# A change to a kernel

A Trainium2 kernel in raw Bass. Each change is traced through the code before it is run; then its result is given, and at the end why.

## The inputs

From the reference program:

~~~python
D_MODEL = 1024
BATCH = 1
SEQ = 512
DEPTH = 2
GRID_W = 64
CTX_LEN = 256
N_EVEN = (DEPTH + 1) // 2
N_ODD = DEPTH // 2
RMS_EPS = 1e-6
POOL_WIDTH = D_MODEL // 2
POOL_WINDOWS = (2, 4, 8, 16)
POOL_GROUP = POOL_WIDTH // len(POOL_WINDOWS)
HG_WIDTH = D_MODEL // 2
HG_HEAD_DIM = 128
HG_HEADS = HG_WIDTH // HG_HEAD_DIM
HG_CHUNK = 64
AB_IN = POOL_WIDTH + 5 * HG_WIDTH
AB_MIX = POOL_WIDTH + HG_WIDTH
ATT_HEAD_DIM = 128
ATT_HEADS = D_MODEL // ATT_HEAD_DIM
ATT_KV_HEADS = 2
ATT_GROUP = ATT_HEADS // ATT_KV_HEADS
ATT_IN = (ATT_HEADS + 2 * ATT_KV_HEADS) * ATT_HEAD_DIM
Q_BLOCK = 128
ROPE_THETA = 10000.0
FFN_HIDDEN = ((8 * D_MODEL + 3 * 256 - 1) // (3 * 256)) * 256
F32 = jnp.float32
N_A_LAYERS = DEPTH // 2
N_B_LAYERS = DEPTH - N_A_LAYERS
GATED_NORM_EPS = 1e-5
SSM_EXPAND = 2
SSM_D_INNER = SSM_EXPAND * D_MODEL
SSM_HEAD_DIM = 64
SSM_N_HEADS = SSM_D_INNER // SSM_HEAD_DIM
SSM_N_GROUPS = 8
SSM_D_STATE = 128
SSM_CONV = 4
SSM_CHUNK = 128
FFN_DIM = 2816
def setup_inputs(seed=0):
    out = dict(first_inputs(seed))
    for name, value in second_inputs(seed + 1).items():
        if name != "x":
            out[name + "_2"] = value
    return out
def setup_inputs(seed=0):
    import zlib
    import numpy as np
    out = dict(_drawn_inputs(seed))
    spreads = {}
    factors = {'norm_g': 2.796,
     'hg_lower': 8.0,
     'hg_onorm_g': 8.0,
     'att_qnorm_g': 8.0,
     'att_knorm_g': 8.0,
     'a_norm_2': 4.427,
     'ssm_conv_b_2': 4.906,
     'ssm_d_2': 200.0,
     'ssm_norm_2': 6.759,
     'kv_norm_2': 8.0,
     'b_norm_2': 8.0,
     'ffn_norm_2': 6.104}
    for name, (base, spread) in spreads.items():
        noise = np.random.default_rng([zlib.crc32(name.encode()), seed]).standard_normal(out[name].shape)
        drawn = base * np.exp(spread * noise) if base else spread * noise
        out[name] = __import__('jax').numpy.asarray(drawn.astype(out[name].dtype))
    for name, factor in factors.items():
        out[name] = (out[name] * factor).astype(out[name].dtype)
    return out
~~~

## The kernel

This version passes the check below. Parts that the changes do not touch are left out, as marked.

~~~python
import numpy as np
import concourse.bass as bass
from concourse import mybir
from contextlib import ExitStack
P = 128
D = 1024
ND = D // P
TL, TC = 512, 256
TA = TL + TC
HID = 2816
NH = HID // P
EPS = 1e-6
# ... lines 13 to 42 left out
def upto(taken, n, seed=0):
    return taken[0], taken[1] + n + seed
class Counts:
    def __init__(self, make):
        self.make, self.sems, self.at = make, {}, {}
# ... lines 48 to 53 left out
def build(nc, xT, ctxT, cvec, vecs, cst, ada0n, ada0, ada1, w_ab_in, w_ab_out, w_pool, w_f0u, w_f0d, w_att_in, w_att_out,
# ... lines 55 to 58 left out
    with ctx:
# ... lines 60 to 69 left out
        K = 1024
# ... lines 71 to 77 left out
        w_raw = [seq(f"w_raw{i}", [P, KC, P]) for i in range(RAW)]
        w_hi = [seq(f"w_hi{i}", [P, KC, P], f32r) for i in range(SPL)]
        w_lo = [seq(f"w_lo{i}", [P, KC, P], f32r) for i in range(SPL)]
        x = seq("x", [P, ND, TL])
        vec = seq("vec", [P, NVEC])
# ... lines 83 to 85 left out
        mods = [seq(f"mods{l}", [P, 2, 48]) for l in range(2)]
        gains = [seq(f"gains{l}", [P, 2, 4, ND]) for l in range(2)]
        epsv = seq("epsv", [P, 4])
        small = seq("small", [P, 64])
        rstd = seq("rstd", [P, TL])
        o_xc = o
        xc = seq("xc", [P, ND, TC])
        A0 = 0
        two = [ctx.enter_context(nc.psum_tensor(f"two{i}", [P, 1024], f32)) for i in range(4)]
        ps = [two[i // 2][:, 512 * (i % 2):512 * (i % 2) + 512] for i in range(8)]
# ... lines 96 to 101 left out
        def arena(name, shape, off, dt=f32):
            t = at(name, shape, A0 + off, dt)
            assert made[name][1] <= A0 + ARENA, name
            return t
        h_hi = arena("h_hi", [P, ND, TL], 0, f32r)
        h_lo = arena("h_lo", [P, ND, TL], 16 * K, f32r)
# ... lines 108 to 113 left out
        c_hi = arena("c_hi", [P, ND, TC], 32 * K, f32r)
        c_lo = arena("c_lo", [P, ND, TC], 40 * K, f32r)
        cnt = Counts(lambda n: ctx.enter_context(nc.semaphore(n)))
        raw_ready = [cnt.take(f"raw_ready{i}", 0)[0] for i in range(RAW)]
        split_done = cnt.take("split_done", 0)[0]
        hi_done = cnt.take("hi_done", 0)[0]
# ... lines 120 to 123 left out
        waited = cnt.take("waited", 0)[0]
# ... lines 125 to 127 left out
        def astep(ins):
            steps["act"] += 1
            ins.then_inc(act_step, 1)
            nc.scalar.wait_ge(act_step, steps["act"])
        def vstep(ins):
            steps["dve"] += 1
            ins.then_inc(dve_step, 1)
            nc.vector.wait_ge(dve_step, steps["dve"])
# ... lines 136 to 140 left out
        progress = {"chunk": 0, "tile": 0, "phase_in": 0}
        phases = []
        class Phase:
            def __init__(self):
                phases.append(self)
            def sp(self, sp): pass
            def pool(self, pool): pass
            def act(self, act): pass
            def dve(self, dve): pass
# ... lines 150 to 156 left out
        third = (arena("third_hi", [P, 8, P], 132 * K, f32r), arena("third_lo", [P, 8, P], 136 * K, f32r))
        fourth = (arena("fourth_hi", [P, 8, P], 128 * K, f32r), arena("fourth_lo", [P, 8, P], 140 * K, f32r))
# ... lines 159 to 167 left out
            def act(self, act, i, q): pass
            def dve(self, dve, i, q): pass
            def pe(self, pe, i, n): pass
            def pe_between(self, pe, i, n, part, k): pass
# ... lines 172 to 179 stand in the diff
                self.third, self.first_after, self.quad = third, first_after, len(own) == RAW - SPL + 1
                self.seam_peel = tuple(sorted({1, 2, *peel})) if self.quad else None
                self.side, self.gate_ctx, self.early, self.free_k = side or Side(), gate_ctx, early, free_k
                self.spl = 2 * SPL if hi_act else SPL
# ... lines 184 to 187 left out
                self.chunk0, self.tile0 = progress["chunk"], progress["tile"]
                progress["chunk"] += tiles * parts
# ... lines 190 to 215 left out
            def pool(self, pool):
                def turn(i, a):
                    seam = self.quad and isinstance(i, int)
                    for at_, j in enumerate((*range(SPL, RAW), *range(SPL)) if seam and i == 0 else range(RAW)):
                        s = j % self.spl
                        c = self.chunk0 // RAW
                        pool.wait_ge(raw_ready[j], 16 * (c + i + 1))
# ... lines 223 to 233 left out
                            pool.wait_ge(chunk_done, self.chunk0 + n + 1)
# ... lines 235 to 241 stand in the diff
                            pool.wait_ge(*self.own_after)
                        if seam and n == RAW:
                            pool.wait_ge(*self.gate_k(self.kt - 1))
                        nc.gpsimd.tensor_tensor(lo[:, 0:self.kt], w_raw[j][:, 0:self.kt], hi[:, 0:self.kt].bitcast(f32), ALU.subtract).then_inc(split_done, 1)
                self.loops(pool, turn, self.seam_peel if self.quad else self.pe_peel if self.third else None)
            def split(self, i, j):
# ... lines 248 to 382 left out
                self.chunk0, self.tile0 = progress["chunk"], progress["tile"]
# ... lines 384 to 496 left out
            def dve(self, dve):
                for t in range(ND):
                    self.tail.dve(self, dve, t)
                    self.side.dve(dve, t, 0)
                self.tail.dve_end(dve)
        class SquareSum:
            def __init__(self, t=TL, acc=None, bufs=None, bank=6, name="sq", between=(), so_far=None):
                self.n, self.bank, self.between, self.so_far = t, bank, between, so_far
                self.acc, self.bufs = wk[0] if acc is None else acc, wk[2:4] if bufs is None else bufs
                self.sq_ready, self.sq_added, self.sq_summed = cnt.take(f"{name}_ready", ND), cnt.take(f"{name}_added", ND - 2), cnt.take(f"{name}_summed", 1)
                self.done = upto(self.sq_summed, 1)
# ... lines 508 to 531 left out
            def __init__(self):
                self.sum = SquareSum()
                self.rstd_ready = cnt.take("rstd_ready", 1)
                self.done = upto(self.rstd_ready, 1)
            def dve(self, g, dve, t):
                self.sum.dve(dve, t)
                dve.wait_ge(*g.tile_done(t))
                nc.vector.tensor_tensor(x[:, t], x[:, t], g.out(t), ALU.add).then_inc(mm_free, 1)
            def act(self, g, act, t):
                if t == 0:
                    nc.scalar.preload_act_table_set(LN_EXP)
                act.wait_ge(*g.tile_read(t))
                self.sum.act(act, t, x[:, t])
# ... lines 545 to 559 left out
            def tile_ready(self, k):
                return self.product.tile_read(k)
            def rest(self, g, dve, k):
                dve.wait_ge(*upto(self.hi, k + 1))
                nc.vector.tensor_tensor(h_lo[:, k], g.out(k), h_hi[:, k].bitcast(f32), ALU.subtract).then_inc(mm_free, 1)
# ... lines 565 to 590 left out
        x_sum2 = arena("x_sum2", [P, TL], 144 * K)
# ... lines 592 to 609 left out
            def tile_ready(self, k):
                return upto(self.lo, k + 1)
# ... lines 612 to 752 left out
            def __init__(self, gain, next_gain, shift):
                super().__init__(gain, next_gain, shift)
                self.csum = SquareSum(TC, csq[2], csq, 7, "csq")
                self.c_rstd = cnt.take("c_rstd", 1)
# ... lines 757 to 797 left out
            def dve(self, g, dve, t):
                self.sum.dve(dve, t)
# ... lines 800 to 807 left out
        class Rms(Phase):
# ... lines 809 to 816 left out
            def act(self, act):
# ... lines 818 to 824 left out
                act.wait_ge(s, b + self.nt)
                astep(nc.scalar.activation(self.dst[:, 0:self.t], ps[6][:, 0:self.t], ACT.Ln, scale=1.0 / self.count,
                                           bias=epsv[:, self.eps:self.eps + 1]))
                sig(nc.scalar, nc.scalar.activation(self.dst[:, 0:self.t], self.dst[:, 0:self.t], ACT.Exp, scale=-0.5), self.rstd_ready)
            def pe(self, pe):
                for k in range(self.nt):
                    pe.wait_ge(self.sq_ready[0], self.sq_ready[1] + k + 1)
# ... lines 832 to 840 stand in the diff
                self.scaled, self.hi_ready, self.lo_ready = cnt.take("scaled", nt), cnt.take("h_hi_ready", nt), cnt.take("h_lo_ready", nt)
                self.done = (self.lo_ready[0], self.lo_ready[1] + nt)
            def tile_ready(self, k):
                return (self.lo_ready[0], self.lo_ready[1] + k + 1)
            def dve(self, dve):
                dve.wait_ge(*self.rms.done)
                if self.gate:
                    dve.wait_ge(*self.gate)
                for k in range(self.nt + 1):
# ... lines 850 to 852 left out
                    if k >= 1:
                        q = k - 1
                        dve.wait_ge(self.hi_ready[0], self.hi_ready[1] + q + 1)
                        src, hi = self.bufs[q % 2][:, 0:self.t], self.hi(q).bitcast(f32)
                        if self.shift:
                            ins = nc.vector.scalar_tensor_tensor(self.lo(q), src, self.shift(q), hi, ALU.add, ALU.subtract)
                        else:
                            ins = nc.vector.tensor_tensor(self.lo(q), src, hi, ALU.subtract)
                        sig(nc.vector, ins, self.lo_ready)
            def act(self, act):
                for k in range(self.nt):
# ... lines 864 to 871 stand in the diff
                self.x, self.y, self.nt, self.t, self.gain, self.rms, self.gate = xt, yt, nt, t, gain, rms, gate
                self.scaled, self.added = cnt.take("y_scaled", nt), cnt.take("x_added", nt)
            def ready(self, k):
                return (self.added[0], self.added[1] + k + 1)
            def dve(self, dve):
                dve.wait_ge(*(self.rms.done if self.rms else self.gate))
# ... lines 878 to 892 left out
            def __init__(self, name, off):
                self.raw = [arena(f"{name}_raw{i}", [P, D], off + 4 * K * i) for i in range(2)]
                self.c = arena(f"{name}_c", [P, 2, D], off + 8 * K)
                self.junk = [arena(f"{name}_junk{i}", [P, D], off + (16 + 4 * i) * K) for i in range(2)]
        class AdaC(Phase):
            def __init__(self, bufs, gate):
                super().__init__()
                self.bufs, self.gate = bufs, gate
                self.c_in, self.c_ready = cnt.take("c_in", 32), cnt.take("c_ready", 1)
# ... lines 902 to 906 left out
            def act(self, act):
                act.wait_ge(*upto(self.c_in, 32))
                sig(nc.scalar, nc.scalar.activation(self.bufs.c[:, :], self.bufs.c[:, :], ACT.Silu), self.c_ready)
            def dve(self, dve):
                dve.wait_ge(*upto(self.c_ready, 1))
        class AdaRows:
            def __init__(self, w, layer, bufs):
                self.w, self.layer, self.bufs, self.m0, self.col = w, layer, bufs, 32 * layer, 16 - 16 * layer
# ... lines 915 to 924 left out
            def __init__(self, rows, first, per, until):
                self.rows, self.first, self.per, self.until = rows, first, per, until
# ... lines 927 to 931 left out
            def dve(self, dve, i, a, part=0, parts=1):
                if a < self.until:
                    for q in range(part * self.per // parts, (part + 1) * self.per // parts):
                        self.rows.chunk(dve, self.first + self.per * i + q, (self.rows.m0 + self.first) // 2 + (self.per // 2) * i + q // 2, q % 2)
# ... lines 936 to 938 left out
        class RowsSide(Side):
# ... lines 940 to 956 left out
            def sp(self, sp, i, j):
                if i == 0 and j == 3:
                    sp.wait_ge(*upto(self.tail.rstd_ready, 1))
                    for v in range(2):
                        sp.dma_start(row_c[:, v], cvec[v:v + 1, :].to_broadcast([P, D])).then_inc(self.c_in[0], 16)
# ... lines 962 to 967 left out
            def act_first(self, act):
# ... lines 969 to 971 left out
                ins.then_inc(self.c_ready[0], 1)
            def add_ctx(self, dve, k0):
                dve.wait_ge(*upto(self.tail.c_rstd, 1))
                for k in range(k0, k0 + 5):
                    if k < k0 + 4:
                        nc.vector.scalar_tensor_tensor(wk[2 + k % 2][:, 0:TC], yc[:, k], gains[0][:, 1, 1, k:k + 1], rstd_y[:], ALU.mult, ALU.mult).then_inc(self.scaled[0], 1)
                    if k > k0:
                        dve.wait_ge(*upto(self.scaled, k))
                        sig(nc.vector, nc.vector.tensor_tensor(xc[:, k - 1], xc[:, k - 1], wk[2 + (k - 1) % 2][:, 0:TC], ALU.add), self.added)
            def dve(self, dve, i, q):
# ... lines 982 to 989 stand in the diff
                        if n:
                            dve.wait_ge(*upto(self.used, 2 * n - 1))
                        nc.vector.scalar_tensor_tensor(row_junk[:], raw[:], 1.0, two[2][:], ALU.mult, ALU.mult,
                                                       accum_out=mods[1][:, 0, n:n + 1]).then_inc(self.used[0], 1)
                        nc.vector.scalar_tensor_tensor(raw[:], raw[:], 1.0, two[3][:], ALU.mult, ALU.mult,
                                                       accum_out=mods[1][:, 1, n:n + 1]).then_inc(self.used[0], 1)
# ... lines 996 to 999 left out
        class CtxNormSide(Side):
# ... lines 1001 to 1005 left out
            def act(self, act, t, q):
                if t == 0:
                    nc.scalar.activation(ch_sq[:, :, :], xc[:, :, :], ACT.Square, scale=1.0 / 32).then_inc(self.sq[0], 1)
# ... lines 1009 to 1089 left out
        class CtxChainSide(Side):
# ... lines 1091 to 1113 left out
            def act(self, act, i, n):
                if (i, n) == (0, 1):
                    act.wait_ge(*upto(self.added, ND))
                    nc.scalar.activation(ch_sq[:, :, :], xc[:, :, :], ACT.Square, scale=1.0 / 32).then_inc(self.sq[0], 1)
                    nc.scalar.preload_act_table_set(LN_EXP)
                if (i, n) == (0, 3):
                    act.wait_ge(*upto(self.sum, 1))
                    astep(nc.scalar.activation(rstd_c[:], ps[6][:, 0:TC], ACT.Ln, bias=epsv[:, 0:1]))
                    nc.scalar.activation(rstd_c[:], rstd_c[:], ACT.Exp, scale=-0.5).then_inc(self.c_rstd[0], 1)
                if (i, n) in ((1, 0), (1, 1)):
                    for k in range(4 * n, 4 * n + 4):
                        act.wait_ge(*upto(self.norm, k + 1))
                        nc.scalar.activation(c_hi[:, k], wk[k % 2][:, 0:TC], ACT.Identity, bias=self.shift(k)).then_inc(self.hi[0], 1)
            def pe(self, pe, i, n):
                if (i, n) == (0, 2):
                    pe.wait_ge(*upto(self.sq, 1))
                    for k in range(ND):
# ... lines 1131 to 1245 stand in the diff
                    last = nc.vector.tensor_tensor(sums[:, v], ps[4][:, 0:32].rearrange("p (n v) -> p v n", v=2)[:, v], V("ada_b", 0, 16), ALU.add)
                vstep(last)
                for v in range(2):
# ... lines 1249 to 1254 stand in the diff
                self.layer, self.a, self.b, self.gates, self.gate = layer, a, b, gates, gate
# ... lines 1256 to 1272 left out
        LAT, CTX = slice(TC, TA), slice(0, TC)
# ... lines 1274 to 1299 left out
            def __init__(self):
                super().__init__()
                self.val = loaded(2)
                self.diff, self.lb = cnt.take("lb_diff", 1), cnt.take("lb_ready", 1)
# ... lines 1304 to 1308 left out
            def dve(self, dve):
                sig(nc.vector, nc.vector.tensor_tensor(small[:, 24:32], V("hg_lower", 0, 8), V("hg_lower", 8, 8), ALU.subtract), self.diff)
                dve.wait_ge(self.lb[0], self.lb[1] + 1)
                vstep(nc.vector.tensor_scalar(omlv, lbv, -1.0, 1.0, ALU.mult, ALU.add))
            def act(self, act):
                act.wait_ge(self.diff[0], self.diff[1] + 1)
                sig(nc.scalar, nc.scalar.activation(lbv, small[:, 24:32], ACT.Sigmoid), self.lb)
        class Windows:
            def __init__(self, edges):
                self.edges = edges
                self.ready = cnt.take("pool_y", 4)
# ... lines 1320 to 1360 left out
        class FirstHead(Side):
            def __init__(self, start):
                self.start = start
# ... lines 1364 to 1370 stand in the diff
                    hg.diagonal(pe, 0)
            def pe_between(self, pe, i, n, part, k):
                at_ = ((1, 0, 6), (1, 1, 5), (2, 0, 2), (2, 0, 6), (2, 1, 4), (3, 0, 1), (3, 0, 6))
                if isinstance(i, int) and i == 5 and (n, part, k) in at_:
# ... lines 1375 to 1722 left out
                def rest(t):
                    dve.wait_ge(*upto(self.mix_hi, t + 1))
                    nc.vector.tensor_tensor(mix_lo[4 + t][:], z[:, 11 + 4 * t], mix_hi[4 + t][:].bitcast(f32), ALU.subtract).then_inc(self.mix_lo[0], 1)
# ... lines 1726 to 1805 left out
            def __init__(self, t, hi_buf, lo_buf):
                self.t, self.hi_buf, self.lo_buf = t, hi_buf, lo_buf
                self.silu, self.gated, self.hi = cnt.take("silu_ready", NH), cnt.take("swiglu_gated", NH), cnt.take("hid_hi_ready", NH)
# ... lines 1809 to 1954 left out
            def __init__(self, gate):
                super().__init__()
                self.gate, self.val = gate, loaded(2)
# ... lines 1958 to 1998 left out
            def __init__(self, gain):
                self.gain, self.free = gain, cnt.take("h_free", ND - 1)
                self.scaled, self.hi, self.lo = cnt.take("x_scaled", ND), cnt.take("h_hi_ready", ND), cnt.take("h_lo_ready", ND)
            def tile_ready(self, k):
                return upto(self.lo, k + 1)
# ... lines 2004 to 2153 left out
                        nc.vector.tensor_tensor(self.heads[h]["lo"], ps[6 + h % 2][:], self.heads[h]["hi"].bitcast(f32), ALU.subtract).then_inc(self.lo[0], 1)
# ... lines 2155 to 2183 left out
        o2_hi = [arena(f"o2_hi{h}", [P, TL], (56 + 2 * h) * K, f32r) for h in range(8)]
        o2_lo = [arena(f"o2_lo{h}", [P, TL], (72 + 2 * h) * K, f32r) for h in range(8)]
# ... lines 2186 to 2291 left out
                def rest(h):
                    dve.wait_ge(*upto(self.hi, h + 1))
                    nc.vector.tensor_tensor(o2_lo[h][:], d_out[h % 2][:], o2_hi[h][:].bitcast(f32), ALU.subtract).then_inc(self.lo[0], 1)
# ... lines 2295 to 2369 left out
            def __init__(self, tail):
                self.tail, self.scaled = tail, cnt.take("scaled", 32)
                self.first, self.tap, self.out = cnt.take("conv_first", 32), cnt.take("conv_tap", 2 * 32), cnt.take("conv_out", 32)
# ... lines 2373 to 2543 left out
        class Ssd(Phase):
# ... lines 2545 to 2547 left out
                self.w_z, self.chunk0, self.tile0 = product.w, progress["chunk"], progress["tile"]
# ... lines 2549 to 2766 left out
                def rounded(g):
                    for t in range(2):
                        act.wait_ge(*upto(self.scaled, 2 * g + t + 1))
                        nc.scalar.copy(ssm_hi[2 * g + t][:], s_out[t][:]).then_inc(self.hi[0], 1)
# ... lines 2771 to 2798 left out
            def dve(self, dve):
# ... lines 2800 to 2824 left out
                def rest(g):
                    for t in range(2):
                        dve.wait_ge(*upto(self.hi, 2 * g + t + 1))
                        nc.vector.tensor_tensor(ssm_lo[2 * g + t][:], s_out[t][:], ssm_hi[2 * g + t][:].bitcast(f32), ALU.subtract).then_inc(self.lo[0], 1)
# ... lines 2829 to 2861 left out
                for g in range(NG):
# ... lines 2863 to 2883 left out
                    for k in range(4):
                        if k == 2 and g + 1 < NG:
                            gates(g)
                        for t in range(2):
# ... lines 2888 to 2897 left out
                            elif k == 2:
                                ins = nc.vector.scalar_tensor_tensor(e, x_, vec[:, a + 2 * g + t:a + 2 * g + t + 1], e, ALU.mult, ALU.add)
                            else:
                                dve.wait_ge(*upto(self.z_gated, 2 * g + t + 1))
                                ins = nc.vector.tensor_tensor(x_, e, z_gate[(2 * g + t) % 4][:], ALU.mult)
# ... lines 2903 to 2907 left out
            def __init__(self, layer, tail):
                self.layer, self.tail, self.scaled = layer, tail, cnt.take("scaled", 2 * NH)
                self.first, self.tap = cnt.take("conv_first", 2 * NH), cnt.take("conv_tap", 4 * NH)
                self.silu, self.gated, self.hi = cnt.take("silu_ready", NH), cnt.take("swiglu_gated", NH), cnt.take("hid_hi_ready", NH)
# ... lines 2912 to 2950 left out
            def __init__(self):
                super().__init__()
# ... lines 2953 to 2964 left out
            def act(self, act):
                act.sem_inc(mm_free, NBANK)
                act.wait_ge(const_in, 32)
                act.wait_ge(dve_step, 1)
# ... lines 2969 to 2974 left out
        class Store(Phase):
            def __init__(self, rms):
                super().__init__()
                self.rms, self.scaled = rms, cnt.take("out_scaled", ND)
            def dve(self, dve):
                dve.wait_ge(*self.rms.done)
                for k in range(ND):
                    sig(nc.vector, nc.vector.scalar_tensor_tensor(y[:, k], x[:, k], V("final_norm", k), rstd[:], ALU.mult, ALU.mult), self.scaled)
# ... lines 2983 to 2988 left out
        xt, xct = lambda k: x[:, k], lambda k: xc[:, k]
        yt, yct = lambda k: y[:, k], lambda k: yc[:, k]
        hhi, hlo = lambda k: h_hi[:, k], lambda k: h_lo[:, k]
# ... lines 2992 to 2995 left out
        gain = lambda v, q, l=0: lambda k: gains[l][:, v, q, k:k + 1]
        shift = lambda v, q, l=0: lambda k: mods[l][:, v, 24 * q + k:24 * q + k + 1]
        vgain = lambda name, i=0: lambda k: V(name, i + k)
# ... lines 2999 to 3005 stand in the diff
        AdaC(ada_bufs0, None)
# ... lines 3007 to 3009 left out
        def first_mixer_dve(g, dve, i, a):
# ... lines 3011 to 3013 left out
                wins.dve(g, dve, a - 4)
# ... lines 3015 to 3021 stand in the diff
        gm = OutGemm(w_ab_out, 1, 8, lambda k: (mix_hi[k][:, LAT], mix_lo[k][:, LAT]), tail, ctx_rhs=lambda k: (mix_hi[k][:, CTX], mix_lo[k][:, CTX]),
                     k_gate=lambda k: upto(hg.pool_lo, 4) if k < 4 else upto(hg.mix_lo, k - 3), banks=(0, 1, 4), ctx_banks=(2, 3, 5), led=2, third=third, third_free=upto(hg.o_ready, HEADS - 1))
        hg.product = gm
        def product(tail, g):
            tail.product = g
            return g
        def ffn_add(up, down, ap, evac, tail, early=None, first_after=0):
            g = Gemm(up, 2 * NH, 1, 8, hrhs, evac_act=evac.act, evac_dve=evac.dve, gate_k=ap and ap.tile_ready, table=ACT.Silu, early=early,
                     own=(third, fourth, fifth) if ap else (), own_after=ap and ap.total_begun, first_after=first_after)
            return product(tail, OutGemm(down, 2, KC, lambda k: (hid_hi[:, k], hid_lo[:, k]), tail, banks=(4, 5, 7, 3),
                                         k_gate=lambda k: (mm_free, NBANK + g.tile0 + 2 * k + 2), bank_gate=g.all_read))
        rows1 = RowsSide(ada1, tail)
        sw = Swiglu(TL, hid_hi, hid_lo)
        gu = Gemm(w_f0u, 2 * NH, 1, 8, hrhs, evac_act=sw.act, evac_dve=sw.dve, gate_k=tail.tile_ready, table=ACT.Silu, side=rows1, peel=tuple(range(1, 11)),
                  own=(third, fourth0, fifth), own_after=tail.total_begun)
        tail = YTail(y, TL, ps[7])
        cn = CtxNormSide(gain(1, 2), shift(1, 1))
        gm = OutGemm(w_f0d, 2, KC, lambda k: (hid_hi[:, k], hid_lo[:, k]), tail, gate=rows1.done,
                     k_gate=lambda k: (mm_free, NBANK + gu.tile0 + 2 * k + 2), bank_gate=(mm_free, NBANK + gu.tile0 + 42), side=cn)
# ... lines 3041 to 3046 left out
        gm = OutGemm(w_f0d, 2, KC, lambda k: (hidc_hi[:, k], hidc_lo[:, k]), tail, gate=guc.all_read, t=TC, hi_act=True)
# ... lines 3048 to 3062 left out
        gm = Gemm(w_att_in, 12, 1, 8, lambda k: (h_hi[:, k], h_lat_lo[:, k]), ctx_rhs=crhs, ctx_from=8, evac_act=z1_evac, peel=(1, 2), gate=lat.done,
                  side=hs, gate_ctx=cc.done)
        hs.product = gm
        rp = Rope(hs)
        tk = Tokens([(z1[:, 10 + v, c * P:(c + 1) * P], v1[:, v * 6 + c]) for v in range(2) for c in range(6)], gm.all_read, inside=True)
        at_ = at1 = Attention([dict(q=(q_hi[h], z1_lo[:, h, 0:TL]), k=(k_hi[h // 4], z1_lo[:, 8 + h // 4]),
                              values=[v1[:, (h // 4) * 6 + c] for c in range(6)],
                              hi=o1_hi[h][:], lo=o1_lo[h][:]) for h in range(8)], rp, tk)
        r = SeamTail(gain(0, 1, 1), gain(0, 2, 1), shift(0, 1, 1), so_far=(1, 2, 3))
        gm = OutGemm(w_att_out, 1, 8, lambda k: (o1_hi[k][:], o1_lo[k][:]), r, k_gate=lambda k: upto(at1.lo, k + 1), after={1: rp.done})
        ap, r = r, SeamTail(gain(0, 3, 1), vgain("a_norm"), so_far=(1, 2, 0))
        gm = ffn_add(w_f1u, w_f1d, ap, Swiglu(TL, hid_hi, hid_lo), r)
        sc = SsmConv(r)
        dt = DtSide(at_.done)
        gm = Gemm(w_ssm, 32, 1, 8, hrhs, evac_act=sc.act, evac_dve=sc.dve, peel=(1, 2, 3, 4, 5, 6, 7), gate_k=r.tile_ready, table=ACT.Silu, side=dt, own=(third, fourth, fifth))
        s = Ssd(gm, sc.out, dt)
        r = AddGainTail(vgain("ffn_norm"), p_acc, p_sq)
        gm = product(r, OutGemm(w_ssm_out, 2, 8, lambda k: (ssm_hi[k][:], ssm_lo[k][:]), r, gate=upto(s.prev, 4 * NG), bank_gate=s.y_tile(NG - 1, 1),
# ... lines 3081 to 3083 left out
        def conv_ffn(layer, up, down, before, r, first_after=0):
# ... lines 3085 to 3090 left out
        gm = Gemm(w_kv, 12, 1, 8, hrhs, evac_act=re.act, evac_dve=re.dve, peel=(1, 2), early=r, side=ng, free_k=ng.free[0])
        ng.last_read = (chunk_done, gm.tile(2, 3))
        re = RopeEvac(q2, 24, tuple(range(8, 24)), rt.val, 24, r)
        tk = TokenSide([(kv[:, 6 + v, c * P:(c + 1) * P], v2[:, v * 4 + c]) for v in range(6) for c in range(4)])
# ... lines 3095 to 3101 stand in the diff
        SEEDS = [(cnt.sems[n], v) for n, v in (("ada_used", 4),) if n in cnt.sems]
        block = ctx.enter_context(nc.Block())
# ... lines 3104 to 3225 left out
~~~

## The check

Each version is built for the chip and then run in the instruction-level simulator with its race detector on. The run must end, and the outputs must be finite and agree with the reference within bounds. A version can fail by a data race, a semaphore race, a deadlock, NaN or inf, wrong values, a read of memory that it has not written, or a refusal by the build. The simulator fills memory that was never written with NaN and refuses most reads of bytes that still belong to an earlier tile.

## Change 1, to the kernel above

~~~diff
--- before.py
+++ after.py
@@ -172,8 +172,9 @@
         class Gemm(Phase):
             def __init__(self, w, tiles, parts, kt, rhs, t=TL, ctx_rhs=None, ctx_from=0, evac_act=None, evac_dve=None,
                          peel=(), gate=None, gate_k=None, gate_c=None, rows=None, table=None, hi_act=False, side=None, gate_ctx=None,
-                         early=None, free_k=None, third=None, first_after=0, own=(), own_after=None, ctx_pairs=False, preloaded=0):
+                         early=None, free_k=None, third=None, first_after=0, own=(), own_after=None, ctx_pairs=False, preloaded=0, rounded=0):
                 super().__init__()
+                self.rounded = rounded
                 self.preloaded = preloaded
                 self.ctx_pairs = ctx_pairs
                 self.own, self.own_after = own, own_after
@@ -235,7 +236,7 @@
                         else:
                             pool.wait_ge(chunk_done, self.chunk0 + (n - 1 if i else SPL))
                         pool.sem_inc(waited, 1)
-                        if not self.hi_act or a == 0:
+                        if (not self.hi_act or a == 0) and not (isinstance(i, int) and n < self.rounded):
                             nc.gpsimd.tensor_scalar(hi[:, 0:self.kt], w_raw[j][:, 0:self.kt], 1.0, 1.0, ALU.mult, ALU.mult).then_inc(hi_done, 1)
                         pool.wait_ge(hi_done, self.chunk0 + RAW * i + at_ + 1)
                         if seam and n == SPL - 1 and self.own_after:
@@ -832,9 +833,8 @@
                     nc.tensor.matmul(ps[6][:, 0:self.t], ones[:], self.bufs[k % 2][:, 0:self.t], start=k == 0,
                                      stop=k == self.nt - 1).then_inc(self.sq_summed[0], 1)
         class Apply(Phase):
-            def __init__(self, src, nt, t, gain, shift, hi, lo, rms, gate=None, by=None, bufs=None, inside=None):
+            def __init__(self, src, nt, t, gain, shift, hi, lo, rms, gate=None, by=None, bufs=None):
                 super().__init__()
-                self.inside = inside or {}
                 self.by, self.bufs = rstd if by is None else by, bufs or wk
                 self.src, self.nt, self.t, self.gain, self.shift, self.hi, self.lo = src, nt, t, gain, shift, hi, lo
                 self.rms, self.gate = rms, gate
@@ -864,8 +864,6 @@
                     act.wait_ge(self.scaled[0], self.scaled[1] + k + 1)
                     bias = self.shift(k) if self.shift else 0.0
                     sig(nc.scalar, nc.scalar.activation(self.hi(k), self.bufs[k % 2][:, 0:self.t], ACT.Identity, bias=bias), self.hi_ready)
-                    if k in self.inside:
-                        self.inside[k](act)
         class Residual(Phase):
             def __init__(self, xt, yt, nt, t, gain, rms, gate=None):
                 super().__init__()
@@ -982,8 +980,9 @@
                 if isinstance(i, int) and i == 0:
                     self.add_ctx(dve, 4 * q)
                     if q == 0:
-                        dve.wait_ge(*upto(self.c_ready, 1))
-                for p in (3 * i, 3 * i + 1) if q == 0 else (3 * i + 2,):
+                        return
+                    dve.wait_ge(*upto(self.c_ready, 1))
+                for p in (0, 1) if i == 0 else (3 * i - 1, 3 * i) if q == 0 else (3 * i + 1,):
                     for j in range(2 if p < 24 else 0):
                         n, raw = 2 * p + j, row_raw[2 * (p % 2) + j]
                         dve.wait_ge(*upto(self.row_in[2 * (p % 2) + j], 16 * (p // 2 + 1)))
@@ -1131,115 +1130,127 @@
                         last = nc.tensor.matmul(ps[6][:, 0:TC], ones[:], ch_sq[:, k], start=k == 0, stop=k == ND - 1)
                     last.then_inc(self.sum[0], 1)
         ada_n = [arena(f"ada_n{k}", [P, 2 * D], (48 + 8 * k if k < 6 else 64 + 8 * k) * K) for k in range(ND)]
-        ada_lo = [arena(f"ada_lo{k}", [P, 2 * D], (48 + 8 * k if k < 6 else 64 + 8 * k) * K, f32r) for k in range(ND)]
-        ada_hi = [arena(f"ada_hi{i}", [P, 512], (24 + 2 * i if i < 4 else 132 + 2 * i) * K, f32r) for i in range(6)]
+        SPLIT_ROWS = (4, 6)
+        ada_lo = {k: arena(f"ada_lo{k}", [P, 2 * D], (48 + 8 * k if k < 6 else 64 + 8 * k) * K, f32r) for k in SPLIT_ROWS}
+        ada_hi = {k: arena(f"ada_hi{k}", [P, 2 * D], (24 if k == 4 else 96) * K, f32r) for k in SPLIT_ROWS}
         ada_row = arena("ada_row", [4, 2 * D], 32 * K)
         x_sq = arena("x_sq", [P, ND, TL], 0)
         xc_sq = arena("xc_sq", [P, ND, TC], 48 * K)
-        c_silu = arena("c_silu", [P, ND, 2], 40 * K)
+        c_full = arena("c_full", [P, ND, 4], 40 * K)
         c_four = arena("c_four", [P, ND, 4], 40 * K + 256, f32r)
+        x_norm = arena("x_norm", [P, ND, TL], 104 * K)
         row_pair = small[0:4, 0:2]
         class Start(Phase):
             def __init__(self, w):
                 super().__init__()
                 self.w = w
+                n = 4 * len(SPLIT_ROWS)
                 self.w_in = [cnt.take(f"row_in{k}", 16) for k in range(ND)]
                 self.x_in, self.xc_in = cnt.take("x_in", 16), cnt.take("xc_in", 16)
-                self.c_hi, self.c_ready, self.sq, self.xc_squared = cnt.take("c_ready", 1), cnt.take("st_c", 2), cnt.take("st_sq", 2), cnt.take("c_sq", 1)
-                self.hi, self.lo, self.used = cnt.take("hg_mix_hi", 4 * ND), cnt.take("hg_mix_lo", 4 * ND), cnt.take("row_used", 4 * ND)
+                self.c_hi, self.c_ready, self.sq, self.xc_squared = cnt.take("c_ready", 1), cnt.take("st_c", 3), cnt.take("st_sq", 2), cnt.take("c_sq", 4)
+                self.hi, self.lo = cnt.take("hg_mix_hi", n), cnt.take("hg_mix_lo", n)
                 self.folded, self.c_folded = cnt.take("st_folded", 1), cnt.take("lc_folded", 3)
                 self.summed, self.c_summed = cnt.take("st_sums", 1), cnt.take("c_sum", 1)
-                self.copied, self.dve_copied, self.turned = cnt.take("st_copied", 2), cnt.take("turned_copied", 2), cnt.take("st_turned", 1)
+                self.in_ps, self.copied, self.turned = cnt.take("st_rows", 4), cnt.take("st_copied", 4), cnt.take("st_turned", 1)
                 self.mods, self.rstd, self.rstd_c = cnt.take("st_mods", 1), cnt.take("rstd_ready", 1), cnt.take("c_rstd", 1)
                 self.done = upto(self.rstd, 1)
             def sp(self, sp):
-                def chunk(j):
-                    sp.dma_start(w_raw[j][:, 0:8], self.w[j:j + 1].rearrange("o p k f -> (o p) k f")).then_inc(raw_ready[j], 16)
                 for k in range(ND):
                     if k == 3:
                         sp.dma_start(x[:, :, :], xT.rearrange("(k p) t -> p k t", p=P)).then_inc(self.x_in[0], 16)
-                    if k == ND - 1:
-                        chunk(0)
                     sp.dma_start(ada_n[k][:], ada0n[k:k + 1].rearrange("o p f -> (o p) f")).then_inc(self.w_in[k][0], 16)
-                chunk(1)
+                for j in range(2):
+                    sp.dma_start(w_raw[j][:, 0:8], self.w[j:j + 1].rearrange("o p k f -> (o p) k f")).then_inc(raw_ready[j], 16)
                 sp.dma_start(xc[:, :, :], ctxT.rearrange("(k p) t -> p k t", p=P)).then_inc(self.xc_in[0], 16)
+            def piece(self, k, q):
+                return 4 * SPLIT_ROWS.index(k) + q + 1
             def pe(self, pe):
-                pe.wait_ge(*upto(self.c_ready, 2))
-                def turn(q):
-                    pe.wait_ge(*(upto(self.copied, q + 1) if q < 2 else upto(self.dve_copied, q - 1)))
-                    for n in range(4 * q, 4 * q + 4):
-                        last = nc.tensor.matmul(ps[4][:, 2 * n:2 * n + 2], ada_row[:, n * P:(n + 1) * P], row_pair, start=n == 0, stop=True, skip_group_check=True)
-                    return last
+                pe.wait_ge(*upto(self.c_ready, 3))
                 for k in range(ND):
+                    split = k in SPLIT_ROWS
+                    if not split:
+                        pe.wait_ge(*upto(self.w_in[k], 16))
                     for q in range(4):
-                        p, cols = 4 * k + q, slice(512 * q, 512 * q + 512)
-                        pe.wait_ge(*upto(self.hi, p + 1))
-                        nc.tensor.matmul(ps[q][0:4, :], c_four[:, k], ada_hi[p % 6][:], start=k == 0, stop=False)
-                        pe.wait_ge(*upto(self.lo, p + 1))
-                        nc.tensor.matmul(ps[q][0:4, :], c_four[:, k], ada_lo[k][:, cols], start=False, stop=k == ND - 1).then_inc(self.used[0], 1)
-                    if k == 5:
+                        cols = slice(512 * q, 512 * q + 512)
+                        if split:
+                            pe.wait_ge(*upto(self.hi, self.piece(k, q)))
+                            nc.tensor.matmul(ps[q][0:4, :], c_four[:, k], ada_hi[k][:, cols], start=False, stop=False)
+                            pe.wait_ge(*upto(self.lo, self.piece(k, q)))
+                            nc.tensor.matmul(ps[q][0:4, :], c_four[:, k], ada_lo[k][:, cols], start=False, stop=False)
+                        else:
+                            last = nc.tensor.matmul(ps[q][0:4, :], c_full[:, k], ada_n[k][:, cols], start=k == 0, stop=k == ND - 1)
+                            if k == ND - 1:
+                                last.then_inc(self.in_ps[0], 1)
+                    if k == 4:
                         pe.wait_ge(*upto(self.folded, 1))
                         nc.tensor.matmul(ps[6][:], ones[:], x_sq[:, 0], start=True, stop=True).then_inc(self.summed[0], 1)
                 for q in range(4):
-                    last = turn(q)
+                    pe.wait_ge(*upto(self.copied, q + 1))
+                    for n in range(4 * q, 4 * q + 4):
+                        last = nc.tensor.matmul(ps[4][:, 2 * n:2 * n + 2], ada_row[:, n * P:(n + 1) * P], row_pair, start=n == 0, stop=True, skip_group_check=True)
                 last.then_inc(self.turned[0], 1)
             def ctx_sum(self, pe):
                 pe.wait_ge(*upto(self.c_folded, 3))
                 nc.tensor.matmul(ps[7][:, 0:TC], ones[:], xc_sq[:, 0], start=True, stop=True).then_inc(self.c_summed[0], 1)
             def pool_fold(self, pool):
-                pool.wait_ge(*upto(self.xc_squared, 1))
+                pool.wait_ge(*upto(self.xc_squared, 4))
                 for i, n in enumerate((4, 2, 1)):
                     nc.gpsimd.tensor_tensor(xc_sq[:, 0:n], xc_sq[:, 0:n], xc_sq[:, n:2 * n], ALU.add).then_inc(self.c_folded[0], 1)
                     pool.wait_ge(*upto(self.c_folded, i + 1))
+            def ctx_square(self, act, i):
+                act.wait_ge(*upto(self.xc_in, 16))
+                nc.scalar.activation(xc_sq[:, 2 * i:2 * i + 2], xc[:, 2 * i:2 * i + 2], ACT.Square, scale=1.0 / 32).then_inc(self.xc_squared[0], 1)
             def ctx_rstd(self, act):
                 act.wait_ge(*upto(self.c_summed, 1))
                 astep(nc.scalar.activation(ps[7][:, 0:TC], ps[7][:, 0:TC], ACT.Ln, bias=epsv[:, 0:1]))
                 nc.scalar.activation(ps[7][:, 0:TC], ps[7][:, 0:TC], ACT.Exp, scale=-0.5).then_inc(self.rstd_c[0], 1)
             def act(self, act):
                 a, w = VEC["c"]
-                astep(nc.scalar.activation(c_silu[:, :, :].rearrange("p k v -> p (k v)"), vec[:, a:a + w], ACT.Silu))
-                nc.scalar.copy(c_four[:, :, 0:2], c_silu[:, :, :]).then_inc(self.c_hi[0], 1)
+                act.wait_ge(*upto(self.c_ready, 1))
+                astep(nc.scalar.activation(c_full[:, :, 0:2], vec[:, a:a + w].rearrange("p (k v) -> p k v", v=2), ACT.Silu))
+                nc.scalar.copy(c_four[:, :, 0:2], c_full[:, :, 0:2]).then_inc(self.c_hi[0], 1)
                 nc.scalar.preload_act_table_set(LN_EXP)
                 def rounded(k):
                     act.wait_ge(*upto(self.w_in[k], 16))
                     for q in range(4):
-                        p = 4 * k + q
-                        if p >= 6:
-                            act.wait_ge(*upto(self.used, p - 5))
-                        nc.scalar.copy(ada_hi[p % 6][:], ada_n[k][:, 512 * q:512 * q + 512]).then_inc(self.hi[0], 1)
-                for k in range(ND):
-                    rounded(k)
-                    if k == 2:
-                        act.wait_ge(*upto(self.x_in, 16))
-                        for i in range(2):
-                            nc.scalar.activation(x_sq[:, 4 * i:4 * i + 4], x[:, 4 * i:4 * i + 4], ACT.Square, scale=1.0 / 32).then_inc(self.sq[0], 1)
-                    if k == 5:
-                        act.wait_ge(*upto(self.summed, 1))
-                        nc.scalar.copy(x_sum2[:], ps[6][:])
-                        astep(nc.scalar.activation(ps[6][:], ps[6][:], ACT.Ln, bias=epsv[:, 0:1]))
-                        nc.scalar.activation(ps[6][:], ps[6][:], ACT.Exp, scale=-0.5).then_inc(self.rstd[0], 1)
-                for q in range(2):
-                    act.wait_ge(*upto(self.used, 4 * ND - 3 + q))
+                        cols = slice(512 * q, 512 * q + 512)
+                        nc.scalar.copy(ada_hi[k][:, cols], ada_n[k][:, cols]).then_inc(self.hi[0], 1)
+                act.wait_ge(*upto(self.x_in, 16))
+                for i in range(2):
+                    nc.scalar.activation(x_sq[:, 4 * i:4 * i + 4], x[:, 4 * i:4 * i + 4], ACT.Square, scale=1.0 / 32).then_inc(self.sq[0], 1)
+                rounded(4)
+                act.wait_ge(*upto(self.summed, 1))
+                nc.scalar.copy(x_sum2[:], ps[6][:])
+                astep(nc.scalar.activation(ps[6][:], ps[6][:], ACT.Ln, bias=epsv[:, 0:1]))
+                nc.scalar.activation(ps[6][:], ps[6][:], ACT.Exp, scale=-0.5).then_inc(self.rstd[0], 1)
+                rounded(6)
+                for q in range(4):
+                    if q == 1:
+                        act.wait_ge(raw_ready[0], 16)
+                        nc.scalar.copy(w_hi[0][:, 0:8], w_raw[0][:, 0:8]).then_inc(hi_done, 1)
+                    act.wait_ge(*upto(self.in_ps, q + 1))
                     nc.scalar.copy(ada_row[:, 512 * q:512 * q + 512], ps[q][0:4, :]).then_inc(self.copied[0], 1)
-                act.wait_ge(*upto(self.xc_in, 16))
-                nc.scalar.activation(xc_sq[:, :, :], xc[:, :, :], ACT.Square, scale=1.0 / 32).then_inc(self.xc_squared[0], 1)
             def dve(self, dve):
+                nc.vector.memset(c_full[:, :, :], 0.0).then_inc(self.c_ready[0], 1)
                 nc.vector.tensor_tensor(row_pair, ident[0:4, 0:2], ident[0:4, 2:4], ALU.add).then_inc(self.c_ready[0], 1)
                 dve.wait_ge(*upto(self.c_hi, 1))
-                nc.vector.tensor_tensor(c_four[:, :, 2:4], c_silu[:, :, :], c_four[:, :, 0:2].bitcast(f32), ALU.subtract).then_inc(self.c_ready[0], 1)
+                nc.vector.tensor_tensor(c_four[:, :, 2:4], c_full[:, :, 0:2], c_four[:, :, 0:2].bitcast(f32), ALU.subtract).then_inc(self.c_ready[0], 1)
+                def rest(k):
+                    for q in range(4):
+                        cols = slice(512 * q, 512 * q + 512)
+                        dve.wait_ge(*upto(self.hi, self.piece(k, q)))
+                        nc.vector.tensor_tensor(ada_lo[k][:, cols], ada_n[k][:, cols], ada_hi[k][:, cols].bitcast(f32), ALU.subtract).then_inc(self.lo[0], 1)
+                dve.wait_ge(*upto(self.sq, 2))
+                vstep(nc.vector.tensor_tensor(x_sq[:, 0:4], x_sq[:, 0:4], x_sq[:, 4:8], ALU.add))
+                vstep(nc.vector.tensor_tensor(x_sq[:, 0:2], x_sq[:, 0:2], x_sq[:, 2:4], ALU.add))
+                nc.vector.tensor_tensor(x_sq[:, 0], x_sq[:, 0], x_sq[:, 1], ALU.add).then_inc(self.folded[0], 1)
+                rest(4)
+                dve.wait_ge(*upto(self.rstd, 1))
                 for k in range(ND):
-                    for q in range(4):
-                        p, cols = 4 * k + q, slice(512 * q, 512 * q + 512)
-                        dve.wait_ge(*upto(self.hi, p + 1))
-                        nc.vector.tensor_tensor(ada_lo[k][:, cols], ada_n[k][:, cols], ada_hi[p % 6][:].bitcast(f32), ALU.subtract).then_inc(self.lo[0], 1)
-                    if k == 3:
-                        dve.wait_ge(*upto(self.sq, 2))
-                        vstep(nc.vector.tensor_tensor(x_sq[:, 0:4], x_sq[:, 0:4], x_sq[:, 4:8], ALU.add))
-                        vstep(nc.vector.tensor_tensor(x_sq[:, 0:2], x_sq[:, 0:2], x_sq[:, 2:4], ALU.add))
-                        nc.vector.tensor_tensor(x_sq[:, 0], x_sq[:, 0], x_sq[:, 1], ALU.add).then_inc(self.folded[0], 1)
-                for q in range(2, 4):
-                    dve.wait_ge(*upto(self.used, 4 * ND - 3 + q))
-                    nc.vector.tensor_copy(ada_row[:, 512 * q:512 * q + 512], ps[q][0:4, :]).then_inc(self.dve_copied[0], 1)
+                    if k == 2:
+                        rest(6)
+                    last = nc.vector.tensor_tensor(x_norm[:, k], x[:, k], ps[6][:], ALU.mult)
+                vstep(last)
                 dve.wait_ge(*upto(self.turned, 1))
                 sums = ps[5][:, 0:32].rearrange("p (v n) -> p v n", v=2)
                 for v in range(2):
@@ -1249,6 +1260,28 @@
                     nc.vector.scalar_tensor_tensor(gains[0][:, v, 0], sums[:, v, 8:16], 1.0, V("norm_g", 0, 8), ALU.add, ALU.mult)
                     last = nc.vector.tensor_copy(mods[0][:, v, 0:16], sums[:, v])
                 sig(nc.vector, last, self.mods)
+        class FirstApply(Phase):
+            def __init__(self, start, gain, shift):
+                super().__init__()
+                self.start, self.gain, self.shift = start, gain, shift
+                self.scaled, self.hi_ready, self.lo_ready = cnt.take("scaled", ND), cnt.take("h_hi_ready", ND), cnt.take("h_lo_ready", ND)
+            def tile_ready(self, k):
+                return upto(self.lo_ready, k + 1)
+            def act(self, act):
+                act.wait_ge(*upto(self.start.mods, 1))
+                for k in range(ND):
+                    nc.scalar.activation(h_hi[:, k], x_norm[:, k], ACT.Identity, scale=self.gain(k), bias=self.shift(k)).then_inc(self.hi_ready[0], 1)
+                    if 1 <= k < 5:
+                        self.start.ctx_square(act, k - 1)
+                self.start.ctx_rstd(act)
+            def dve(self, dve):
+                for k in range(ND):
+                    v = ps[2 + k % 2][:]
+                    nc.vector.tensor_scalar(v, x_norm[:, k], self.gain(k), self.shift(k), ALU.mult, ALU.add).then_inc(self.scaled[0], 1)
+                    dve.wait_ge(*upto(self.scaled, k + 1))
+                    dve.wait_ge(*upto(self.hi_ready, k + 1))
+                    nc.vector.tensor_tensor(h_lo[:, k], v, h_hi[:, k].bitcast(f32), ALU.subtract).then_inc(self.lo_ready[0], 1)
+                    dve.wait_ge(*upto(self.lo_ready, k + 1))
         class AdaEnd(Phase):
             def __init__(self, layer, a, b, gates, gate):
                 super().__init__()
@@ -1364,7 +1397,7 @@
             def pool(self, pool):
                 self.start.pool_fold(pool)
             def pe_first(self, pe, k):
-                if k == 4:
+                if k == 5:
                     self.start.ctx_sum(pe)
             def pe(self, pe, i, n):
                 if isinstance(i, int) and (i, n) == (5, 0):
@@ -2999,7 +3032,7 @@
         same = lambda g: lambda k: g
         Load()
         st = Start(w_ab_in)
-        ap = Apply(xt, ND, TL, gain(0, 0), shift(0, 0), hhi, hlo, st, by=ps[6], bufs=ps[2:4], inside={5: st.ctx_rstd})
+        ap = FirstApply(st, gain(0, 0), shift(0, 0))
         apc = Apply(xct, ND, TC, gain(1, 0), shift(1, 0), lambda k: c_hi[:, k], lambda k: c_lo[:, k], st, by=ps[7], bufs=ps[2:4], gate=upto(st.rstd_c, 1))
         ada_bufs0 = AdaBufs("ada0", 96 * K)
         rows0 = AdaRows(ada0, 0, ada_bufs0)
@@ -3015,7 +3048,7 @@
             if a == 4:
                 hg.queries(dve, 0)
         gm = Gemm(w_ab_in, 24, 1, 8, hrhs, ctx_rhs=crhs, evac_act=z_evac_act, peel=(1, 2, 3, 4, 5), gate_k=ap.tile_ready, gate_c=apc.tile_ready, rows=turns0, third=third,
-                  evac_dve=first_mixer_dve, side=FirstHead(st), ctx_pairs=True, preloaded=2)
+                  evac_dve=first_mixer_dve, side=FirstHead(st), ctx_pairs=True, preloaded=2, rounded=1)
         AdaEnd(0, 16, 48, (1, 2, 3), (ada_used, 4 + 2 * 32))
         hg = Hgrn(gm.all_read, wins)
         tail = BothSeamTail(gain(0, 1), gain(0, 2), shift(0, 1))
@@ -3095,7 +3128,7 @@
         gm = Gemm(w_q, 24, 1, 8, hrhs, evac_act=re.act, evac_dve=re.dve, peel=(1, 2, 3, 4, 5), early=ng, side=tk)
         at_ = tk.attention = Dilated(gm, tk, ng.last_read)
         r = AddGainTail(vgain("ffn_norm", 8))
-        gm = product(r, OutGemm(w_o, 1, 8, lambda k: (o2_hi[k][:], o2_lo[k][:]), r, k_gate=lambda k: upto(at_.lo, k + 1), banks=(0, 4, 5, 7), led=2))
+        gm = product(r, OutGemm(w_o, 1, 8, lambda k: (o2_hi[k][:], o2_lo[k][:]), r, k_gate=lambda k: upto(at_.lo, k + 1), banks=(0, 4, 5, 7), led=2, third=fourth, third_free=upto(at_.mixed, 6)))
         at_.out = gm
         r = conv_ffn(1, w_f3u, w_f3d, r, AddTail())
         Store(r)
~~~

### Trace

1. Hunks in order.
 - `Gemm` gains `rounded`; Pool skips the `w_hi` rounding for `n < self.rounded`.
 - `Apply` loses `inside`, in its constructor and in its `act`.
 - `RowsSide.dve` shifts its pair index `p`.
 - `Start` is rewritten. Only rows 4 and 6 are split into f32r; the other six multiply fp32 `c_full` by `ada_n`. New arenas are `ada_hi[4]`, `ada_hi[6]`, `c_full` and `x_norm`; new or resized semaphores are `st_rows` 4, `st_c` 3, `c_sq` 4, `st_copied` 4, and `hg_mix_hi` and `hg_mix_lo` 8 each.
 - `FirstApply` replaces `Apply` for the latents and uses `ps[2]` and `ps[3]`.
 - `ctx_sum` moves from `k == 4` to `k == 5`.
 - The call sites pass `rounded=1`, and the `w_o` `OutGemm` takes `third=fourth`.

2. `rounded`: is `hi_done` still counted in order? ACT does `nc.scalar.copy(w_hi[0][:, 0:8], w_raw[0][:, 0:8]).then_inc(hi_done, 1)` after `raw_ready[0]` reaches 16. Pool skips the rounding of its first chunk but still runs `pool.wait_ge(hi_done, self.chunk0 + RAW * i + at_ + 1)`, which is 1 for that chunk. Its own next increment comes after that wait, so the first increment can only be ACT's. The definition of `n` is left out; read as the chunk number, the count closes at that wait.

3. `RowsSide` pairs. At i=0, q=0 returns and q=1 takes (0, 1). At i=1 the trips take (2, 3) and (4), at i=2 (5, 6) and (7). At i=7 they take (20, 21) and (22), and at i=8, q=0, (23, 24), where 24 is dropped by `p < 24`. All 24 pairs are met once. The consumer is `gu`, with 44 tiles and a peel up to 10, so trip 8 is among those it names.

4. `Start`, small operands. `c_full` is 8·4·4 = 128 bytes at 40 K and `c_four` begins at 40 K + 256, so they are apart. DVE's memset makes `st_c` 1, and ACT's SiLU waits for 1 before writing columns 0:2. The third increment needs `c_hi`, which follows both ACT writes, and PE waits for 3. Columns 2:4 stay zero, so fp32 rows contribute nothing to output rows 2 and 3, which `row_pair` would add. The values close.

5. PSUM groups. Row 0 starts each of `ps[0..3]` with `start=k == 0`, and row 7 stops it. Rows 4 and 6 issue hi and lo with `start=False`. The Trainium skill's PSUM rules say a write without the first flag adds where the bit is set; each bank has one group, so the sum is kept. `in_ps` reaches 1 to 4 on row 7, and ACT copies `ps[q]` after `q + 1`.

6. Could the new waits form a cycle? `piece(4, q)` is 1..4 and `piece(6, q)` is 5..8. ACT squares x, rounds row 4, waits for `summed`, then rounds row 6. PE gives `summed` after row 4, which needs `hi` 4, `lo` 4 and `folded`. DVE folds before `rest(4)`, so `lo` 4 arrives without needing `rstd`. DVE then waits for `rstd`, which ACT gives after `summed`. `rest(6)` waits for `hi` 5..8, which ACT produces after `rstd`, once `w_in[6]` has reached 16. No cycle appears in these lines.

7. Arena bytes in `Start`. Rows 0..5 of `ada_n` fill 48..96 K. Row 6 is at 64 + 48 = 112 K, 8 K long: 112..120 K. Row 7 is 120..128 K. `ada_hi[4]` is 24..32 K and `ada_hi[6]` 96..104 K. `ada_row` is 32..40 K. `x_norm` is 8·512·4 = 16384 bytes at 104 K: 104..120 K. Thus `x_norm[:, 4]` to `x_norm[:, 7]` lie exactly on `ada_n[6]`, which is also `ada_lo[6]`: tile 4 is 112..114 K, the bytes of `ada_lo[6][:, 0:512]`.

8. Does anything keep DVE's `x_norm[:, 4]` behind PE's read of `ada_lo[6]`? DVE's loop runs k=0 and k=1, then `rest(6)` at k=2, which writes `ada_lo[6]` and raises `lo` to 5..8. It then writes `x_norm` tiles 2 and 3, and tile 4 at 112 K, with no wait in the loop body: `last = nc.vector.tensor_tensor(x_norm[:, k], x[:, k], ps[6][:], ALU.mult)`.
 - PE, for row 6, runs `pe.wait_ge(*upto(self.lo, self.piece(k, q)))` and then reads `ada_lo[k][:, cols]`. That wait orders PE after DVE's earlier write, not DVE's later write after PE's read. None of these row-6 matmuls increments a semaphore.
 - DVE's first wait that follows those matmuls is `dve.wait_ge(*upto(self.turned, 1))`, after all eight tiles. The waits for `hi` and `rstd` cover ACT's rounding and, through `summed`, PE's rows 0 to 4 only.
 - Another reader of 112 K, ACT's `copy(ada_hi[k]...)` from `ada_n[6]`, is covered by the `hi` waits in `rest(6)`; the PE read is not. This is an unordered read and write on different engines, on every schedule.

9. A second overlap: `ada_bufs0` is `AdaBufs("ada0", 96 * K)`, so its `raw` is 96..104 K and its `c` 104..112 K, on `ada_hi[6]` and `x_norm[:, 0:4]`. `AdaC(ada_bufs0, None)` has no gate, but its DMA lines are left out, so no verdict rests here.

10. `FirstApply`. DVE's writes to `ps[2]` and `ps[3]` follow `turned`, which follows ACT's four copies. `h_lo` (16..32 K) over `ada_hi[4]`, and `h_hi` (0..16 K) over `x_sq`, are also behind PE's uses by `turned` and `mods`. DVE's first `tensor_scalar` reads `self.shift(0)` just after `mods[0]` was written on the same engine, with no printed wait; the body of `sig` is left out, so this stays a second suspicion. The skill's VectorE page says such a read with no semaphore can be stale.

11. `ctx_square` runs four times (k=1..4), reaching the 4 that `pool_fold` waits for. `ctx_sum` at k=5 needs only Pool and ACT work that does not wait for PE's later tiles. `xc_sq` at 48..56 K covers `ada_n[0]`, whose PE read ended before `mods`. For the `w_o` `OutGemm`, `at_.mixed` is defined out of view.

12. Weighing. Counts and values close and no cycle was found. The fault certain from printed lines is step 8: DVE's `x_norm[:, 4]` to `x_norm[:, 7]` against PE's reads of `ada_lo[6]`, at the very start of the kernel. The forecast is that the race detector reports a data race there, ahead of any value comparison.

Verdict before the run: it fails with a data race (chance of passing: 5 in 100).

### Result

The version failed with a data race.

~~~text
RaceCondition: Single-core race (core 0)
WRITE(x_norm_140) without proper synchronization with prior op WRITE(ada0_c_335) that updates c_in to 16, but this WRITE only waited on c_in >= 0. The prior op is SDMA packets on HWDGE queue of SP (qSPDynamicHW) engines 0,1,2,3,4,5,6,7,8,9,10,11,12,13,14,15 (#14 on engine 0).
Prior Instruction I-373 :  SP DMACopy out=[dt.float32@ada0_c_335_set:[[2048, 128], [1, 1024]]] in=[dt.float32@cvec_set:[[0, 128], [1, 1024]]] queue=qSPDynamicHW mode=Copy oob_is_err=True cce_op=AluOpType.bypass single_packet=False ant_dge_precooked=True  update:S[c_in]+=16
Current Instruction I-6429 : DVE TensorTensor wait:S[rstd_ready]>=1 out=[dt.float32@x_norm_140_set:[[4096, 128], [1, 512]]] in=[dt.float32@x_57_set:[[4096, 128], [1, 512]], dt.float32@two3_set:[[1024, 128], [1, 512]]] op=AluOpType.mult 
~~~

## Trying a fix

Step 9 named this overlap but gave no verdict. `ada0_c` lies at 104..112 K. The SP copy into it, I-373, raises `c_in` by 16; DVE's first write of `x_norm`, I-6429, waits for `rstd_ready` and so covers `c_in` only to 0. `AdaC(ada_bufs0, None)` has no gate. The line that places `x_norm` at 104 K set it off. The race of step 8, on 112..120 K, has the same origin. `ada_hi[6]` at 96 K repeats the slip on `ada0`'s raw buffers, whose loads likely run as early. A repair by placement must supply bytes that are already dead. Rows 1 to 3 of `ada_n`, 56..80 K, are last read before PE raises `summed`, which already precedes both writers; waits on `c_in` would leave step 8 open.

~~~diff
--- before.py
+++ after.py
@@ -1133,5 +1133,5 @@
         SPLIT_ROWS = (4, 6)
         ada_lo = {k: arena(f"ada_lo{k}", [P, 2 * D], (48 + 8 * k if k < 6 else 64 + 8 * k) * K, f32r) for k in SPLIT_ROWS}
-        ada_hi = {k: arena(f"ada_hi{k}", [P, 2 * D], (24 if k == 4 else 96) * K, f32r) for k in SPLIT_ROWS}
+        ada_hi = {k: arena(f"ada_hi{k}", [P, 2 * D], (24 if k == 4 else 72) * K, f32r) for k in SPLIT_ROWS}
         ada_row = arena("ada_row", [4, 2 * D], 32 * K)
         x_sq = arena("x_sq", [P, ND, TL], 0)
@@ -1139,5 +1139,5 @@
         c_full = arena("c_full", [P, ND, 4], 40 * K)
         c_four = arena("c_four", [P, ND, 4], 40 * K + 256, f32r)
-        x_norm = arena("x_norm", [P, ND, TL], 104 * K)
+        x_norm = arena("x_norm", [P, ND, TL], 56 * K)
         row_pair = small[0:4, 0:2]
         class Start(Phase):
~~~

`x_norm` takes 56..72 K and `ada_hi[6]` 72..80 K, clear of `ada0`, of `ada_n[6]` and of `xc_sq` at 48..56 K. ACT waits for `summed` before `rounded(6)`, and DVE waits for `rstd`, which follows it. No count changes. The new risk is a left-out writer of 56..72 K while `FirstApply` still reads it. The suspicion of step 10 about `mods`, and the unseen `third=fourth` gate, may still show. Chance of passing: 77 in 100.

The patched version passed the check.

The run confirms the two moves together: no race is reported and the outputs agree; the patched version was not run on a chip. It cures the fault by placement, adds no wait and gives up nothing of the change. Neither move was run alone, so the need to move `ada_hi[6]`, which the try rested on left-out loads, is unproven.

## Why change 1 failed

Two engines may not write the same bytes unordered; the rule is the message's. Before the change, `Start` kept 96 to 112 K empty: `ada_n` stopped at 96 K and resumed at 112 K.

A chip could be harmed (not run): the later write can destroy either `c` before its SiLU or the normalised x before it is read.

The trace in hindsight. Step 8 decided the forecast, but with another pair than the one reported. Step 9 held the reported overlap, `c` at "104..112 K" on `x_norm[:, 0:4]`, and set it aside because the DMA lines are left out.

Step 12 is right that a data race is reported and false about the place: "the race detector reports a data race there" means `ada_lo[6]`; the message names another pair.

Step 8's arithmetic recounts correctly: tile 4 begins at 112 K, on `ada_lo[6]`, and PE's reads are unordered with it. No run reported that pair, and the patched version lacks the overlap. Step 10's suspicion about `mods` did not show in the patched version's run, though the body of `sig` is left out and that version was not run on a chip. Steps 2 and 9 rested on left-out lines.

To carry over. When a change places a new buffer in a hand-laid arena, list every buffer over those bytes, including those a later phase fills by DMA with no gate. For each pair of accesses of which at least one writes, find what orders them, or choose other bytes.
